# A change to a kernel

A Trainium2 kernel in raw Bass. Each change is traced through the code before it is run; then its result is given, and at the end why.

## The inputs

From the reference program:

~~~python
D_MODEL = 1024
BATCH = 1
SEQ = 256
DEPTH = 2
CHUNK = 64
D_FF = 4096
LN_EPS = 1e-5
NORM_EPS = 1e-6
H_A = 4
DK_A = 128
DV_A = 128
CONV_K = 4
A_QK = H_A * DK_A
A_V = H_A * DV_A
H_B = 4
D_B = 128
B_PREV = 8
REL_CLIP = 128
B_W = H_B * D_B
H_C = 8
HKV_C = 2
G_C = H_C // HKV_C
D_C = 64
WINDOW = 128
C_PREV = WINDOW // CHUNK
C_Q = H_C * D_C
C_KV = HKV_C * D_C
N_BRANCH = 3
IN_SPLITS = (A_QK, A_QK, A_V, H_A, H_A, A_V, B_W, B_W, B_W, C_Q, C_KV, C_KV)
D_IN = sum(IN_SPLITS)
N_EVEN = (DEPTH + 1) // 2
N_ODD = DEPTH // 2
EPS = 1e-6
ROPE_THETA = 10000.0
D_FF_2 = -(-(8 * D_MODEL) // (3 * 256)) * 256
CONV_WIDTH = D_MODEL // 2
POOL_WIDTH = D_MODEL - CONV_WIDTH
POOL_WINDOWS = (2, 4, 8, 16)
POOL_GROUP = POOL_WIDTH // len(POOL_WINDOWS)
SHORT_CONV_K = 3
EVEN_IN = 3 * CONV_WIDTH + POOL_WIDTH
HEAD_DIM = 64
NSA_WIDTH = D_MODEL // 2
NSA_HEADS = NSA_WIDTH // HEAD_DIM
NSA_KV_GROUPS = 2
GROUP_SIZE = NSA_HEADS // NSA_KV_GROUPS
KV_WIDTH = NSA_KV_GROUPS * HEAD_DIM
def setup_inputs(seed=0):
    out = dict(first_inputs(seed))
    for name, value in second_inputs(seed + 1).items():
        if name != "x":
            out[name + "_2"] = value
    return out
def setup_inputs(seed=0):
    import zlib
    import numpy as np
    out = dict(_drawn_inputs(seed))
    spreads = {}
    factors = {'b_in': 8.0,
     'a_log': 3.249,
     'gdn_norm_g': 8.0,
     'rel_bias': 8.0,
     'sinks': 8.0,
     'b_gate': 8.0,
     'q_norm_2': 8.0,
     'k_norm_2': 8.0,
     'cmp_pos_2': 6.027,
     'conf_dw_b_2': 7.311,
     'conf_ln_g_2': 4.925,
     'conf_ln_b_2': 8.0}
    for name, (base, spread) in spreads.items():
        noise = np.random.default_rng([zlib.crc32(name.encode()), seed]).standard_normal(out[name].shape)
        drawn = base * np.exp(spread * noise) if base else spread * noise
        out[name] = jnp.asarray(drawn.astype(out[name].dtype))
    for name, factor in factors.items():
        out[name] = (out[name] * factor).astype(out[name].dtype)
    return out
~~~

## The kernel

This version passes the check below. Parts that the changes do not touch are left out, as marked.

~~~python
from contextlib import ExitStack
import numpy as np
import concourse.bass as bass
from concourse import mybir
ALU = mybir.AluOpType
ACT = mybir.ActivationFunctionType
AX = mybir.AxisListType.X
F = mybir.dt.float32
R = mybir.dt.float32r
P = 128
T = 256
D = 1024
K = 1024
NEG = -1e30
ALPHA = 4.0 ** 0.25
KU = 2
UW = 520
# ... lines 18 to 24 stand in the diff
C_CMB = C_CM1 + 2 * 32
C_COS = C_CMB + 2 * 32
C_SIN = C_COS + 2 * 32
# ... lines 28 to 33 stand in the diff
    same = i // 64 == j // 64
    zero = np.zeros((P, P), np.float32)
    def level(s, a, b):
        return ((a // (2 * s) == b // (2 * s)) & (a % (2 * s) >= s) & (b % (2 * s) < s)).astype(np.float32)
    m = {
        "ident": (i == j).astype(np.float32),
        "flip": (i + j == P - 1).astype(np.float32),
        "tri": (same & (i <= j)).astype(np.float32),
# ... lines 42 to 55 stand in the diff
        out[:, n * P:(n + 1) * P] = m[name]
    pos = np.arange(T)
    n = np.arange(32)
# ... lines 59 to 61 left out
    for at, table in ((C_CM1, seen.astype(np.float32)), (C_CMB, np.where(seen, 0.0, NEG)),
                      (C_COS, np.cos(ang)), (C_SIN, np.sin(ang))):
# ... lines 64 to 85 left out
    def up(self, *events, by=1):
        self.count += by
        for event in events:
            self.value[event] = self.count
        return self.handle, by
class Signals:
# ... lines 92 to 102 left out
        "rel_g", "even_v", "even_a", "even_g",
        "odd_v", "odd_a", "odd_g",
# ... lines 105 to 111 stand in the diff
    def __getitem__(self, name):
        return self.every[name]
# ... lines 114 to 124 left out
        self.n, self.nk, self.src = n, src.shape[1], src
        self.used = ("unit", n)
    def place(self, slot, after):
        self.slot, self.after = slot, after
        self.h, self.l = slot
        self.hi_out, self.lo_out = (v[:, 0:self.nk, 0:self.src.shape[2]] for v in slot)
class Tiles:
# ... lines 132 to 135 left out
        self.CO = sb("CO", [P, NCONST])
# ... lines 137 to 153 left out
        def at(kb, name, shape, dt=F):
            n = 4
            for s in shape[1:]:
                n *= s
            off = int(kb * K)
            assert off + n <= room, (name, off + n, room)
            tile = nc.alloc_sbuf_tensor_at(name, shape, dt, offset=base + off)
            return tile[tuple(slice(None) for _ in shape)]
        self.cm = {n: self.CO[:, k * P:(k + 1) * P] for k, n in enumerate(CMAT)}
        self.half = {n: self.CO[:, C_HALF + 64 * k:C_HALF + 64 * k + 64] for k, n in enumerate(CHALF)}
        self.ident = self.cm["ident"]
# ... lines 165 to 167 left out
        self.SX = at(93.5, "SX", [P, 512])
# ... lines 169 to 182 left out
    def mixer1_tiles(self, at):
# ... lines 184 to 193 left out
        self.QP = at(37, "QP", [P, 12, 259])
        self.MG = at(37, "MG", [P, 2, D])
        self.GT = [at(45 + 2 * n, f"GT{n}", [P, 512]) for n in range(2)]
# ... lines 197 to 202 stand in the diff
        self.VN = at(91.5, "VN", [P, 512])
        self.W = {n: at(4 * i, f"g{n}", [P, 8, P]) for i, n in enumerate(("KBE", "VBT", "KDC", "UU"))}
# ... lines 205 to 211 left out
        self.sc = {n: self.SX[:, 272 + 8 * i:280 + 8 * i]
                   for i, n in enumerate(("BE", "T1", "T2", "T3", "GG", "GC", "RE", "EG", "ER", "Z1", "Z2"))}
        self.s2 = {n: v.rearrange("p (t h) -> p t h", t=2) for n, v in self.sc.items()}
# ... lines 215 to 220 stand in the diff
        self.RV = at(16, "RV", [P, 2, 512])
        self.CG = at(20, "CG", [P, 4, T])
# ... lines 223 to 258 left out
    def vector_table(self):
# ... lines 260 to 276 left out
        self.vec, self.staged, self.stage_loads = {}, [], []
# ... lines 278 to 297 left out
        self.small, self.small_loads = {}, []
# ... lines 299 to 303 left out
            c += w
        self.small_slot = {key: f"d_small{n}" for n, key, _, _ in self.small_loads}
# ... lines 306 to 312 stand in the diff
        self.e, self.k, self.s, self.counted, self.passed = e, k, s, counted, {}
    def wait_ge(self, name, event):
        sig = self.s[name]
        value = sig.value[event] if self.counted else 0
        if self.passed.get(name, 0) < value:
            self.passed[name] = value
            self.e.wait_ge(sig.handle, value)
    def wait_each(self, events):
        for name, event in events:
            self.wait_ge(name, event)
    def nothing(self, *args):
        pass
# ... lines 325 to 332 stand in the diff
    gd_apply = gd_applied = gd_state = gd_new = gd_out = gd_update = gd_sum = gd_norm = nothing
    even_begin = pooled = mixed = convolved = even_values = channels = even_part = nothing
# ... lines 335 to 338 left out
class TensorProgram(Program):
    def emptied(self, b):
        self.wait_each(b.emptied)
    def mm3(self, o, xh, xl, wh, wl, start, stop, flip=False):
# ... lines 343 to 349 left out
    def vectors(self, g, b):
        k, r = self.k, self.k.staged[g][0]
        self.wait_ge(f"d_stage{g}", "landed")
        self.wait_ge("d_ident", "landed")
        self.emptied(b)
        self.e.transpose(k.PS[:, b.n, 0:r], k.STG[g][0:r, :], k.ident[0:r, 0:r]).then_inc(*self.s["mm"].up(b.full))
    def turn(self, b, srcs, ready):
        k = self.k
        self.emptied(b)
        self.wait_ge("d_ident", "landed")
# ... lines 360 to 363 left out
    def rows_part(self, u, k0, t, parts, x, first, last):
        k = self.k
        self.wait_ge("lo", u.n)
        for kk in range(u.nk):
# ... lines 368 to 370 left out
            for off, width, bks in parts:
# ... lines 372 to 374 left out
                ins = self.mm3(k.PS[:, bks[t].n, 0:width], x.hi[:, kt, tsl(t)], x.lo[:, kt, tsl(t)],
                               u.h[:, kk, cs], u.l[:, kk, cs], st, sp)
# ... lines 377 to 386 stand in the diff
            for j in range(nt):
                if kt == 0:
                    self.emptied(bks[j])
                cs = tsl(j)
                ins = self.mm3(k.PS[:, bks[j].n, 0:T], x.hi[:, kt, :], x.lo[:, kt, :],
                               u.h[:, kk, cs], u.l[:, kk, cs], kt == 0, kt == 7, flip=True)
                ended = ([bks[j].full] if kt == 7 else []) + ([u.used] if kk == KU - 1 and j == nt - 1 else [])
                if ended:
                    ins.then_inc(*self.s["mm"].up(*ended))
# ... lines 396 to 398 left out
        for kk in range(KU):
# ... lines 400 to 423 left out
    def scores_c(self, A, bks):
# ... lines 425 to 431 left out
    def scores(self, A, b):
# ... lines 433 to 444 left out
    def att_turn(self, A, b):
# ... lines 446 to 451 left out
    def att_out(self, A, b):
# ... lines 453 to 460 left out
    def sums(self, l, pr, b):
# ... lines 462 to 499 left out
    def gd_products(self, l, j0, b):
# ... lines 501 to 504 left out
        for g in range(8):
            for c, r in enumerate(HALVES):
                cols = slice(P * (g // 4) + 64 * c, P * (g // 4) + 64 * c + 64)
# ... lines 508 to 614 left out
        ins = self.e.matmul(k.PS[:, b.n, j * T:j * T + T], k.DG[n % 8], k.ZC[:, j, i:i + T], start=i == 0, stop=i == 30)
# ... lines 616 to 692 left out
        t, nk = I.t, I.nk
# ... lines 694 to 721 left out
        for part, n in ([(part, n) for part in parts for n in range(2)] if t else
                        [(part, n) for n in range(2) for part in parts]):
# ... lines 724 to 747 left out
class ScalarProgram(Program):
# ... lines 749 to 759 left out
    def norm_stats(self, seq, t, eps):
# ... lines 761 to 764 left out
        self.e.activation(k.ST[:, o + 2:o + 3], k.ST[:, o + 1:o + 2], ACT.Sqrt, bias=k.eps[eps],
                          scale=1.0).then_inc(*self.s["ln_a"].up((seq, t)))
    def rms_stats(self, seq, t, rg, x_ready):
# ... lines 768 to 770 left out
        self.e.activation(k.HN[:, t, :], k.X[:, t, :], ACT.Square,
                          accum_out=k.ST[:, o:o + 1]).then_inc(*self.s["rms_a"].up((seq, t, "sq")))
        self.wait_ge("const_v", "eps")
        self.wait_ge("rms_a", (seq, t, "sq"))
        self.e.activation(k.ST[:, o + 1:o + 2], k.ST[:, o:o + 1], ACT.Sqrt, bias=k.eps[1e-6],
                          scale=1.0 / D).then_inc(*self.s["rms_a"].up((seq, t, "root")))
# ... lines 777 to 781 left out
    def softmax_start(self, A):
# ... lines 783 to 787 left out
        for h in range(len(A.hs)):
            ins = self.e.activation(A.pv[:, h, :], A.soft[:, h, :], ACT.Exp, bias=A.neg[:, h:h + 1], scale=A.scale,
                                    accum_out=A.sum[:, h:h + 1])
        ins.then_inc(*self.s["att_a"].up((A.id, "exp")))
    def att_turned(self, A, b):
        n = len(A.blocks) * P
        self.wait_ge("mm", b.full)
        self.e.activation(A.pt[:, 0:n], self.k.PS[:, b.n, 0:n], ACT.Copy).then_inc(*self.s["att_a"].up((A.id, "pt")))
    def split_out(self, event, b, nt, t0, t, hi, lo, rows=slice(0, P)):
        src = self.k.PS[rows, b.n, 0:nt * P].rearrange("p (k n) -> p k n", k=nt)
        self.wait_ge("mm", b.full)
        self.e.activation(hi[rows, t0:t0 + nt, tsl(t)], src, ACT.Copy).then_inc(*self.s["turn_hi"].up(event))
    def decays(self, l):
        k = self.k
        self.wait_ge("proj_v", (l, "ba", 1))
        self.e.activation(k.s2["BE"], k.BA[:, :, 0:4], ACT.Exp, scale=-1.0).then_inc(*self.s["gdn_a"].up((l, "be")))
        self.wait_ge(k.small_slot["a_log", l], "landed")
        self.e.activation(k.EA, k.small["a_log", l], ACT.Exp).then_inc(*self.s["gdn_a"].up((l, "ea")))
        self.wait_ge("gdn_v", (l, "abs"))
        self.e.activation(k.sc["T2"], k.sc["T2"], ACT.Exp, scale=-1.0).then_inc(*self.s["gdn_a"].up((l, "e1")))
    def z_gate(self, l, t):
# ... lines 809 to 811 left out
    def conv_in(self, l, j, b):
        k = self.k
        self.wait_ge("mm", b.full)
# ... lines 815 to 820 stand in the diff
            v = k.QX[:, j - 3:j + 1, :]
            self.wait_ge("gdn_v", (l, "cv", j))
            self.e.activation(v, v, ACT.Silu).then_inc(*self.s["gdn_a"].up((l, "qx", j // 4)))
    def square(self, l, pr):
# ... lines 825 to 827 left out
        if pr >= 2:
            self.wait_ge("mm", (l, "sums", pr - 2))
        self.e.activation((k.SS, k.VN)[pr % 2], src, ACT.Square).then_inc(*self.s["gdn_a"].up((l, "sq", pr)))
    def roots(self, l, b):
# ... lines 832 to 843 left out
    def gd_flipped(self, l, n, to, b):
        k = self.k
        self.wait_ge("mm", b.full)
        self.e.activation(k.WF[to], k.PS[:, b.n, :], ACT.Copy).then_inc(*self.s["gdn_a"].up((l, to)))
# ... lines 848 to 861 left out
    def gd_sum(self, l, t, ba, bb):
        k = self.k
        self.wait_ge("gdn_v", (l, "o", t))
        for h in range(4):
            ins = self.e.activation(k.WF["PW"][:, tsl(h)], k.WF[f"O{t}"][:, tsl(h)], ACT.Square,
                                    accum_out=k.tok["SQ"][:, 4 * t + h:4 * t + h + 1])
# ... lines 868 to 883 left out
    def mixed(self, g, b):
        k = self.k
        self.wait_ge("mm", b.full)
        self.e.activation(k.YTH[:, 4 + g, :], k.PS[:, b.n, 0:T], ACT.Copy,
                          scale=k.vec["pool_scale"][:, g:g + 1]).then_inc(*self.s["even_a"].up(("yh", 4 + g)))
# ... lines 889 to 921 left out
    def rotate(self, kind, t, h0, h1, normed, free):
# ... lines 923 to 929 left out
        self.e.activation(ms, ms, ACT.Sqrt, bias=k.eps[1e-6],
                          scale=1.0 / 64).then_inc(*self.s["odd_a"].up(("rroot", kind, t)))
# ... lines 932 to 999 left out
        c0 = i * 512
        self.wait_ge("mm", b.full)
        self.e.activation(I.pt[:, c0:c0 + 512], k.PS[:, b.n, :], ACT.Copy).then_inc(*self.s["odd_a"].up((I.id, "pt", i)))
    def conf_norm(self, t):
# ... lines 1004 to 1007 left out
        self.e.activation(k.ST[:, o:o + 1], k.ST[:, o + 7:o + 8], ACT.Sqrt, bias=k.eps[1e-6],
                          scale=1.0).then_inc(*self.s["odd_a"].up(("croot", t)))
# ... lines 1010 to 1018 left out
class VectorProgram(Program):
# ... lines 1020 to 1028 left out
    def vectors(self, g, b):
        k = self.k
        r, c0 = k.staged[g]
        self.wait_ge("mm", b.full)
        self.e.tensor_copy(k.VEC[:, c0:c0 + r], k.PS[:, b.n, 0:r]).then_inc(*self.s["vec"].up(g))
# ... lines 1034 to 1094 left out
    def key_query(self, l, part, j, b):
# ... lines 1096 to 1098 left out
        self.e.tensor_scalar(k.QK[:, 4 * part + j, :], k.PS[:, b.n, 0:T], k.vec[("qb", "kb")[part], l][:, j:j + 1],
                             128.0 ** -0.5 if part == 0 else 1.0, ALU.add,
                             ALU.mult).then_inc(*self.s["proj_v"].up((l, "qk", 4 * part + j)))
# ... lines 1102 to 1106 left out
    def kv_out(self, l, kb, vbs):
# ... lines 1108 to 1111 left out
        self.wait_ge("d_bias2", (l, "vc"))
# ... lines 1113 to 1120 left out
    def z_inputs(self, l, t, b0, b1):
        k = self.k
        self.wait_ge("mm", b1.full)
        self.wait_ge("d_bias0", (l, "za"))
        self.e.tensor_tensor(k.Z[:, t, 256:512], k.PS[:, b1.n, 0:256], k.GB[:, 0, 264:520], ALU.add)
        self.e.tensor_tensor(k.Z[:, t, 0:256], k.PS[:, b0.n, 8:264], k.GB[:, 0, 8:264],
# ... lines 1127 to 1154 stand in the diff
    def softmax_end(self, A):
        self.wait_ge("att_a", (A.id, "exp"))
        if A.sink is not None:
            self.e.tensor_tensor(A.sum, A.sum, A.es, ALU.add).then_inc(*self.s["att_v"].up((A.id, "sum")))
            self.wait_ge("att_v", (A.id, "sum"))
        self.e.reciprocal(A.rc, A.sum).then_inc(*self.s["att_v"].up((A.id, "rc")))
    def att_scale(self, A):
        self.wait_ge("att_v", (A.id, "rc"))
        self.e.tensor_tensor(A.pv, A.pv, over(A.rc, A.nk), ALU.mult).then_inc(*self.s["att_v"].up((A.id, "p")))
    def split_out(self, event, b, nt, t0, t, hi, lo, rows=slice(0, P)):
        src = self.k.PS[rows, b.n, 0:nt * P].rearrange("p (k n) -> p k n", k=nt)
        self.wait_ge("turn_hi", event)
        self.e.tensor_tensor(lo[rows, t0:t0 + nt, tsl(t)], src, hi[rows, t0:t0 + nt, tsl(t)].bitcast(F),
                             ALU.subtract).then_inc(*self.s["turn_lo"].up(event))
    def decays(self, l):
        k, sc, s2 = self.k, self.k.sc, self.k.s2
        up = self.s["gdn_v"].up
# ... lines 1172 to 1176 left out
        self.wait_ge(k.small_slot["dt_bias", l], "landed")
# ... lines 1178 to 1201 left out
        self.e.scalar_tensor_tensor(out=sc["T1"], in0=sc["T2"], scalar=2.0, in1=sc["T1"], op0=ALU.mult,
                                    op1=ALU.add).then_inc(*up((l, "soft")))
        self.wait_ge("gdn_v", (l, "soft"))
# ... lines 1205 to 1207 left out
    def conv_silu(self, l, j):
        k = self.k
# ... lines 1210 to 1219 stand in the diff
    def roots(self, l, b):
        k = self.k
        self.wait_ge("gdn_a", (l, "rs"))
        self.e.reciprocal(k.NR, k.NR).then_inc(*self.s["gdn_v"].up((l, "rn")))
    def gate_summed(self, l, b, free):
        k = self.k
        up = self.s["gdn_v"].up
# ... lines 1227 to 1230 left out
        self.e.tensor_tensor(f["B1"], k.s2["BE"], root[:, :, 4:8], ALU.mult).then_inc(*up((l, "b1")))
# ... lines 1232 to 1234 left out
        self.wait_ge("gdn_v", (l, "b1"))
# ... lines 1236 to 1267 left out
    def gd_lower(self, l, b1, b2):
        k = self.k
        kk = k.PS[:, b1.n, :].rearrange("p (g n) -> p g n", g=8)
# ... lines 1271 to 1288 left out
        self.e.tensor_tensor(k.W[to], k.W[to], heads(k.half["ident"], 8), ALU.add).then_inc(*self.s["gdn_v"].up((l, n, 0)))
# ... lines 1290 to 1328 left out
        self.e.tensor_tensor(o[r, :], k.PS[r, bb.n, :], o[r, :], ALU.add).then_inc(*self.s["gdn_v"].up((l, "o", t)))
    def gd_norm(self, l, t):
        k = self.k
        up = self.s["gdn_v"].up
# ... lines 1333 to 1391 left out
        c0 = C_CNT + 16 * g
# ... lines 1393 to 1409 left out
        cw = [k.vec["conva", i][:, j:j + 1] for i in range(3)]
# ... lines 1411 to 1436 left out
        up = self.s["odd_v"].up
# ... lines 1438 to 1469 left out
    def conv_tap(self, i, j):
        k = self.k
        cw = k.vec["dw", i][:, j:j + 1]
# ... lines 1473 to 1493 left out
        up = self.s["odd_v"].up
# ... lines 1495 to 1521 left out
        up = self.s["odd_v"].up
# ... lines 1523 to 1536 left out
    def odd_scale(self, I, i):
        k = self.k
        A = I.views[i]
# ... lines 1540 to 1549 left out
        self.e.tensor_tensor(A.pv, A.pv, over(A.rc, I.nk), ALU.mult).then_inc(*self.s["odd_v"].up((I.id, "p", i)))
# ... lines 1551 to 1555 left out
        up = self.s["odd_v"].up
# ... lines 1557 to 1565 left out
    def conf_back(self, t, b):
        k = self.k
        self.wait_ge("turn_hi", ("conf", t))
        self.e.tensor_tensor(k.OTL[:, 4:8, tsl(t)], k.ZS[:, :, tsl(t)], k.OTH[:, 4:8, tsl(t)].bitcast(F),
                             ALU.subtract).then_inc(*self.s["turn_lo"].up(("conf", t)))
# ... lines 1571 to 1577 stand in the diff
            self.e.dma_start(dst, src).then_inc(*self.s[f"d_stage{g}"].up("landed", by=16))
    def load_gb(self, n, g, b, free):
        k = self.k
        self.wait_each(free)
        self.e.dma_start(k.GB[:, 0, :], g.to_broadcast([P, D])).then_inc(*self.s["d_gb0"].up(n, by=16))
        self.e.dma_start(k.GB[:, 1, :], b.to_broadcast([P, D])).then_inc(*self.s["d_gb1"].up(n, by=16))
    def load_rg(self, n, g, off, free):
        self.wait_each(free)
        self.e.dma_start(self.k.RG[off], g.to_broadcast([P, D])).then_inc(*self.s["d_rg"].up(n, by=16))
    def rel_begin(self, l, free):
        k, a = self.k, self.k.a
        self.wait_each(free)
        self.e.dma_start(k.RBX[:, 64:256], a["rel_bias"][l]).then_inc(*self.s["d_rel"].up(l, by=16))
        self.wait_ge("d_rel", l)
        self.e.tensor_copy(k.RBX[:, 0:64], bcast(k.RBX[:, 64:65], 4, 64))
        self.e.tensor_copy(k.RBX[:, 256:384], bcast(k.RBX[:, 255:256], 4, 128)).then_inc(*self.s["rel_g"].up((l, "rows")))
        self.wait_ge("rel_g", (l, "rows"))
        self.e.dma_start(k.scratch[0:1536].rearrange("(h n) -> h n", h=4),
                         k.RBX[:, :]).then_inc(*self.s["d_rel_out"].up(l, by=16))
        self.wait_ge("d_rel_out", l)
        self.e.dma_start(k.YH[:, :, :], bass.AP(k.scratch.tensor, 0, [[1, P], [384, 4], [1, T]])).then_inc(
            *self.s["d_hankel"].up(l, by=16))
        self.e.dma_start(k.GB[:, 1, 0:512], bcast(a["b_in"][l:l + 1, 3080:3592], P, 512)).then_inc(
            *self.s["d_bias1"].up((l, "vb"), by=16))
        self.e.dma_start(k.GB[:, 1, 512:640], bcast(a["b_in"][l:l + 1, 4232:4360], P, 128)).then_inc(
# ... lines 1603 to 1608 stand in the diff
        self.e.tensor_tensor(k.YH[:, :, 0:P], k.YH[:, :, 0:P], heads(k.cm["pair"], 4),
                             ALU.add).then_inc(*self.s["rel_g"].up((l, "masked")))
    def z_gate(self, l, t):
# ... lines 1612 to 1614 left out
        self.wait_ge(k.small_slot["norm_g", l], "landed")
        self.e.tensor_tensor(zv, zv, heads(k.small["norm_g", l], 4), ALU.mult).then_inc(*self.s["gdn_g"].up((l, "z", t)))
    def gate_summed(self, l, b, free):
        k = self.k
        self.wait_ge("gdn_v", (l, "b2"))
        self.wait_each(free)
# ... lines 1621 to 1741 left out
        self.id, self.t, self.hs, self.nk, self.pv, self.scale = id, t, hs, nk, pv, scale
        self.sink = None
        self.max, self.neg, self.sum, self.rc, self.es = (at[:, 4 * n:4 * n + len(hs)] for n in range(5))
class Item:
    def __init__(self, k, n, t, hs):
        self.id, self.t, self.hs, self.nk = ("odd", n), t, hs, (t + 1) * P
# ... lines 1748 to 1750 left out
    def rows(self, h):
        return slice(64 * (h % 2), 64 * (h % 2) + 64)
    def score(self, bb, x, n):
        c0 = x * self.nk if self.t else (2 * x + n) * P
# ... lines 1755 to 1762 left out
    for _ in gen:
        pass
class Walk:
# ... lines 1766 to 1772 left out
        self.hooks, self.next, self.seq, self.turns, self.loads = [], "", 0, 0, 0
# ... lines 1774 to 1805 left out
    def free(self, u):
        if self.units is not None and (self.more or u.slot not in self.k.more_slots):
            self.slots.append((u.slot, [("mm", u.used)]))
# ... lines 1809 to 1852 left out
    def load_rg(self, g, off, free=()):
# ... lines 1854 to 1856 left out
    def rows(self, w, nk, c0, parts, x, order=None, first_n=2, last_n=2):
        wide = max(off + width for off, width, _ in parts)
        k0s = order or list(range(0, nk, KU))
        nu, g = len(k0s), 0
        if nu <= max(first_n, last_n):
            sizes = [nu]
        else:
            mid = nu - first_n - last_n
            sizes = [first_n] + [2] * (mid // 2) + [1] * (mid % 2) + [last_n]
        for size in sizes:
            held = [(k0, self.take(wsrc(w, k0, min(KU, nk - k0), c0, wide))) for k0 in k0s[g:g + size]]
            for t in range(2):
                for m, (k0, u) in enumerate(held):
                    if m == (len(held) - 1 if t == 0 else min(1, len(held) - 1)):
                        self.late()
                    self.e.rows_part(u, k0, t, parts, x, g == 0 and m == 0, g + m == nu - 1)
                    if t == 1:
# ... lines 1874 to 1885 stand in the diff
        seq = self.seq
        last_n = 4
# ... lines 1888 to 1899 left out
        bks = [self.bank(), self.bank()]
# ... lines 1901 to 1903 left out
        bks = [self.bank(), self.bank()]
        early = self.next == "x" or not ln
        for n, _ in enumerate(self.rows(w, nk, 512, [(0, 512, bks)], x, order, last_n=last_n)):
# ... lines 1907 to 1964 left out
    def pipeline(self, gens, fill, each):
        live = []
        gens = list(gens)
        while gens or live:
            new = [gens.pop(0)] if gens else []
            keep = []
            for n, g in enumerate(new + live):
                if n == len(new + live) - 1:
                    fill(each)
                try:
                    next(g)
                    keep.append(g)
# ... lines 1977 to 1982 stand in the diff
        if A.kind == "c":
            bks = [self.bank(), self.bank()]
# ... lines 1985 to 1991 left out
        else:
            b = self.bank()
            A.sv = k.PS[:, b.n, 0:nh * A.nk].rearrange("p (h n) -> p h n", h=nh)
# ... lines 1995 to 2003 stand in the diff
        e.att_turn(A, b)
        e.att_turned(A, b)
# ... lines 2006 to 2015 left out
        A = Attention(("b", l, n), t, hs, (t + 1) * P, None, k.SX[:, 24 * n:24 * n + 24], 1.0)
        A.kind, A.l = "b", l
        A.pv = k.PP[n % 2][:, 0:len(hs) * A.nk].rearrange("p (h n) -> p h n", h=len(hs))
        A.pt = k.PT[n % 2]
        A.q = lambda h: k.QK[:, h, tsl(t)]
        A.keys = lambda h: k.QK[:, 4 + h, 0:A.nk]
        A.v = lambda h, kt: k.VB[:, kt, tsl(h)]
        A.qk_ready, A.v_ready = [("proj_v", (l, "qk", 7))], [("proj_v", (l, "vb", 1))]
        A.blocks = [(i, kt) for i in range(len(hs)) for kt in range(t + 1)]
        A.out = lambda b, i: k.PS[:, b.n, tsl(i)]
        A.nt, A.t0 = len(hs), hs[0]
# ... lines 2027 to 2030 left out
        A = Attention(("c", l, n), t, hs, (t + 1) * P, None, k.SX[:, 24 * (n % 5):24 * (n % 5) + 24], 0.125)
        A.kind, A.l = "c", l
        A.pv = k.PP[n % 2][:, 0:nh * A.nk].rearrange("p (h n) -> p h n", h=nh)
        A.pt = k.PT[n % 2]
        A.q = lambda h: k.QC[64 * (h % 2):64 * (h % 2) + 64, h // 2, tsl(t)]
        A.keys = lambda h: k.KC[64 * (h % 2):64 * (h % 2) + 64, 0 if h // 4 == h % 2 else 1, 0:A.nk]
        A.v = lambda h, kt: k.VC[:, kt, (h // 4) * 64:(h // 4) * 64 + 64]
        A.qk_ready, A.v_ready = [("proj_v", (l, "kc2"))], [("proj_v", (l, "vc", 1))]
        A.blocks = [(i, kt) for kt in range(t + 1) for i in range(nh)]
        A.sink = k.small["sinks", l][:, hs[0]:hs[0] + nh]
        A.out = lambda b, i: k.PS[64 * (i % 2):64 * (i % 2) + 64, b.n, tsl(i // 2)]
        A.nt, A.t0 = nh // 2, hs[0] // 2
        return A
    def mixer1(self, l):
        k, e, a = self.k, self.e, self.a
        w_in = a["w_in"][l]
        self.end_slots()
        e.rel_begin(l, self.gb)
        bks = [self.bank(), self.bank()]
        run(self.rows(w_in, 8, 3080, [(0, 512, bks)], self.x, first_n=4))
# ... lines 2051 to 2053 left out
        for part, c0 in enumerate((2056, 2568)):
# ... lines 2055 to 2059 left out
        bks = [self.bank() for _ in range(4)]
# ... lines 2061 to 2065 left out
        for k0 in range(0, 8, KU):
# ... lines 2067 to 2076 left out
        todo = []
        def sums(pr):
# ... lines 2079 to 2081 left out
        def roots():
            e.roots(l, self.sum_bank)
            self.drop(self.sum_bank, ("gdn_a", (l, "rs")))
        def norms():
            return [lambda: e.square(l, 0), lambda: (sums(0), e.square(l, 1)), lambda: (sums(1), e.square(l, 2)),
                    lambda: (sums(2), e.square(l, 3)), lambda: (sums(3), roots())]
        def inputs_a():
# ... lines 2089 to 2097 stand in the diff
                        self.drop(b0[t], ("proj_v", (l, "ba", t)))
                    todo.append(lambda: e.decays(l))
# ... lines 2100 to 2106 stand in the diff
                    if part == 2:
# ... lines 2108 to 2116 stand in the diff
                    try:
# ... lines 2118 to 2124 stand in the diff
                for n, (t, hs) in enumerate([(0, [0, 1, 2, 3]), (1, [0, 1]), (1, [2, 3])])]
# ... lines 2126 to 2132 stand in the diff
            for half in range(2):
                g = [self.bank(), self.bank()]
                yield from self.rows(a["w_gate"][l], 8, n * D + half * 512, [(0, 512, g)], self.x)
# ... lines 2136 to 2139 left out
                yield from self.rows(a[f"w_br_{i}"][l], 4, half * 512, [(0, 512, y)], x)
                for t in range(2):
# ... lines 2142 to 2148 stand in the diff
            yield from branch("b", 1, Operand(*k.OH["b"], lambda kt, t: done["b"]))
            e.gate_bias(l, "a", 0, 1, [("gate_v", (l, "b", 1, 1, "m"))])
            yield from branch("c", 2, Operand(*k.OH["c"], lambda kt, t: done["c"]))
            for half in range(2):
                g = [self.bank(), self.bank()]
                yield from self.rows(a["w_gate"][l], 8, half * 512, [(0, 512, g)], self.x)
# ... lines 2155 to 2161 stand in the diff
        ot = {}
        self.delta(l, fill, ot, done["b"] + done["c"])
# ... lines 2164 to 2180 left out
    def delta(self, l, fill, ot, free):
# ... lines 2182 to 2193 left out
        b1, b2 = self.bank(), self.bank()
# ... lines 2195 to 2204 left out
        b1, b2 = self.bank(), self.bank()
# ... lines 2206 to 2219 left out
        for n, sz in enumerate((2, 4, 8, 16, 32)):
# ... lines 2221 to 2226 left out
            b1 = self.bank() if sz < 32 else None
# ... lines 2228 to 2269 left out
    def mixer_even(self):
# ... lines 2271 to 2273 left out
        todo = []
# ... lines 2275 to 2282 left out
        bks = [self.bank(), self.bank()]
        run(self.rows(w, 8, 1536, [(0, 512, bks)], self.x, first_n=4))
# ... lines 2285 to 2293 left out
        for part in (1, 2, 0):
# ... lines 2295 to 2306 left out
    def mixer_odd(self):
# ... lines 2308 to 2331 left out
        def fill(n):
            for _ in range(n):
                next(cpe, None)
        def project(c0, wd, first_n=2):
# ... lines 2336 to 2338 left out
        bks = project(512, 512, 4)
# ... lines 2340 to 2343 left out
        bks = project(1024, 280)
# ... lines 2345 to 2354 left out
        for part, c0 in ((1, 1816), (0, 1304)):
# ... lines 2356 to 2369 left out
        bks = [self.bank(), self.bank()]
        for n, _ in enumerate(self.rows(w, 8, 0, [(0, 512, bks)], self.x)):
# ... lines 2372 to 2419 left out
        def item(n, t, hs):
            I = Item(k, n, t, hs)
# ... lines 2422 to 2465 left out
        small = [compressed(n) for n in range(4)]
# ... lines 2467 to 2556 left out
~~~

## The check

Each version is built for the chip and then run in the instruction-level simulator with its race detector on. The run must end, and the outputs must be finite and agree with the reference within bounds. A version can fail by a data race, a semaphore race, a deadlock, NaN or inf, wrong values, a read of memory that it has not written, or a refusal by the build. The simulator fills memory that was never written with NaN and refuses most reads of bytes that still belong to an earlier tile.

## Change 1, to the kernel above

~~~diff
--- before.py
+++ after.py
@@ -18,7 +18,7 @@
 RAW = 4
 SPL = 6
 LEAD = 4
-CMAT = ["ident", "flip", "tri", "rev", "pair", "causal", "ali1", "ali0"]
+CMAT = ["ident", "flip", "tri", "rev", "pair", "causal"]
 CHALF = ["ident", "strict", "decay", "m1", "t1", "t2", "t4", "t8", "t16", "t32"]
 C_HALF = len(CMAT) * P
 C_CM1 = C_HALF + len(CHALF) * 64
@@ -28,6 +28,8 @@
 C_CNT = C_SIN + 2 * 32
 C_ONE = C_CNT + 4 * 16
 NCONST = C_ONE + P
+C_ALI = NCONST
+NTABLE = C_ALI + 8 * 2 * P
 def shape_constants():
     i = np.arange(P)[:, None]
     j = np.arange(P)[None, :]
@@ -42,14 +44,16 @@
         "rev": (same & (i > j)).astype(np.float32),
         "pair": np.where((i < 64) & (j < 64), NEG, 0.0) + zero,
         "causal": np.where(j <= i, 0.0, NEG) + zero,
-        "ali0": np.where((i < 64) & (j >= 64), -NEG, abs(i - j)) + zero,
-        "ali1": np.where((i >= 64) & (j < 64), -NEG, abs(P + i - j)) + zero,
     }
     a, b = i % 64, np.arange(64)[None, :]
     half = {"ident": a == b, "strict": a > b, "decay": np.where(a >= b, 0.0, NEG), "m1": level(1, a, b)}
     for s in (1, 2, 4, 8, 16, 32):
         half[f"t{s}"] = level(s, b, a)
-    out = np.zeros((P, NCONST), np.float32)
+    out = np.zeros((P, NTABLE), np.float32)
+    near = np.where((i < 64) & (j >= 64), -NEG, abs(i - j))
+    before = np.where((i >= 64) & (j < 64), -NEG, abs(P + i - j))
+    for h in range(8):
+        out[:, C_ALI + 2 * P * h:C_ALI + 2 * P * h + 2 * P] = -8.0 * 2.0 ** -(h + 1) * np.concatenate([before, near], 1)
     for n, name in enumerate(CHALF):
         out[:, C_HALF + 64 * n:C_HALF + 64 * n + 64] = half[name]
     for n, name in enumerate(CMAT):
@@ -105,7 +109,7 @@
     ]
     LOADS = (["d_raw%d" % n for n in range(RAW)] + ["d_x0", "d_x1", "d_ident", "d_const", "d_gb0", "d_gb1", "d_rg"]
              + ["d_small%d" % n for n in range(10)] + ["d_stage%d" % n for n in range(3)]
-             + ["d_rel", "d_rel_out", "d_hankel", "d_bias0", "d_bias1", "d_bias2", "d_pool", "d_w1_0", "d_w1_1", "d_w2"]
+             + ["d_rel", "d_rel_out", "d_hankel", "d_ali", "d_bias0", "d_bias1", "d_bias2", "d_pool", "d_w1_0", "d_w1_1", "d_w2"]
              + ["d_tok%d" % n for n in range(4)] + ["d_pair%d" % n for n in range(4)] + ["d_out"])
     def __init__(self, make):
         self.every = {n: Signal(n, make("s_" + n)) for n in self.COMPUTE + self.LOADS}
@@ -197,6 +201,7 @@
         self.QX = at(49.5, "QX", [P, 12, T])
         self.OH = {i: [at(61.5 + 8 * n + 4 * m, f"O{i}{m}", [P, 4, T], R) for m in range(2)]
                    for n, i in enumerate("abc")}
+        self.ALB = at(61.5, "ALB", [P, 8, 2 * P])
         self.GTA = at(69.5, "GTA", [P, 2, D])
         self.Z = at(85.5, "Z", [P, 2, 512])
         self.SS = at(89.5, "SS", [P, 512])
@@ -215,6 +220,7 @@
         self.EA = self.SX[:, 368:372]
         self.NR = self.SX[:, 376:392]
         self.EX = self.SX[:, 400:432]
+        self.SK = self.SX[:, 488:496]
         self.tok = {n: self.SX[:, 432 + 8 * i:440 + 8 * i] for i, n in enumerate(("B1", "B2", "B3", "RQ", "RQ2", "SQ", "RT"))}
     def even_tiles(self, at):
         self.YTH, self.YTL = at(0, "YTH", [P, 8, T], R), at(8, "YTL", [P, 8, T], R)
@@ -306,7 +312,7 @@
 class Idle:
     def step(self, *args, **kw):
         return self
-    matmul = transpose = activation = tensor_tensor = tensor_scalar = scalar_tensor_tensor = step
+    matmul = transpose = activation = tensor_tensor = tensor_scalar = scalar_tensor_tensor = tensor_tensor_reduce = step
     tensor_copy = tensor_reduce = bn_stats = bn_aggr = reciprocal = memset = dma_start = then_inc = wait_ge = step
 class Program:
     def __init__(self, e, k, s, counted):
@@ -325,8 +331,8 @@
     begin = load = cut = vectors = turn = turn_split = load_gb = load_rg = store = nothing
     rows_part = cols_part = kv_part = residual = keep_stats = norm_stats = norm_apply = rms_stats = nothing
     silu_gate = hidden = rel_begin = value_b = key_query = query_c = kv_out = kv_swap = kv_swapped = nothing
-    decays = z_gate = z_inputs = conv_in = conv_silu = square = sums = roots = nothing
-    scores = scores_c = alibi = softmax_start = softmax_end = att_scale = att_turn = att_turned = att_out = split_out = nothing
+    decays = z_gate = z_inputs = conv_in = conv_first = conv_silu = square = sums = roots = nothing
+    scores = scores_c = sinks = alibi = softmax_start = softmax_end = att_scale = att_turn = att_turned = att_out = split_out = nothing
     gate_bias = gate = branch_out = branch_a_out = gate_a = nothing
     gate_sums = gate_summed = gd_rows = gd_decay = gd_turn = gd_keys = gd_values = gd_products = gd_lower = nothing
     gd_flip = gd_flipped = gd_base = level_mask = level_first = level_mid = level_second = level_add = nothing
@@ -377,10 +383,10 @@
         ended = ([u.used] if t == 1 else []) + ([bks[t].full for _, _, bks in parts] if last else [])
         if ended:
             ins.then_inc(*self.s["mm"].up(*ended))
-    def cols_part(self, u, k0, nt, bks, x):
+    def cols_part(self, u, k0, kks, nt, bks, x):
         k = self.k
         self.wait_ge("lo", u.n)
-        for kk in range(KU):
+        for kk in kks:
             kt = k0 + kk
             self.wait_each(x.ready(kt, 0))
             self.wait_each(x.ready(kt, 1))
@@ -815,6 +821,11 @@
         self.wait_ge("vec", 2)
         self.e.activation(k.QP[:, j, 3:259], k.PS[:, b.n, 0:T], ACT.Identity,
                           bias=k.vec["qkv", l][:, j:j + 1]).then_inc(*self.s["proj_a"].up((l, "q", j)))
+    def conv_first(self, l, j):
+        k = self.k
+        self.wait_ge("proj_a", (l, "q", j))
+        self.e.activation(k.QX[:, j, :], k.QP[:, j, 3:259], ACT.Copy,
+                          scale=k.vec["conv", l, 3][:, j:j + 1]).then_inc(*self.s["proj_a"].up((l, "tap", j)))
     def conv_silu(self, l, j):
         k = self.k
         if j % 4 == 3:
@@ -1127,28 +1138,28 @@
                              ALU.add).then_inc(*self.s["proj_v"].up((l, "z", t)))
         self.e.tensor_tensor(k.BA[:, t, :], k.PS[:, b0.n, 0:8], k.GB[:, 0, 0:8],
                              ALU.add).then_inc(*self.s["proj_v"].up((l, "ba", t)))
+    def sinks(self, l):
+        k = self.k
+        self.wait_ge(k.small_slot["sinks", l], "landed")
+        self.e.tensor_scalar(k.SK, k.small["sinks", l], 8.0, None, ALU.mult).then_inc(*self.s["att_v"].up((l, "sk")))
     def alibi(self, A, bks):
         k = self.k
-        a0 = CMAT.index("ali1") * P
-        al = k.CO[:, a0:a0 + 2 * P] if A.t else k.CO[:, a0 + P:a0 + 2 * P]
         self.wait_ge("mm", bks[1].full)
-        self.wait_ge("d_const", "landed")
+        self.wait_ge("d_ali", A.l)
+        self.wait_ge("att_v", (A.l, "sk"))
         for n, h in enumerate(A.hs):
-            ins = self.e.scalar_tensor_tensor(out=A.soft[:, n, :], in0=al, scalar=-8.0 * 2.0 ** -(h + 1),
-                                              in1=A.sv[n], op0=ALU.mult, op1=ALU.add)
+            ins = self.e.tensor_tensor_reduce(out=A.soft[:, n, :], in0=k.ALB[:, h, 2 * P - A.nk:2 * P], in1=A.sv[n], scale=1.0,
+                                              scalar=k.SK[:, h:h + 1], op0=ALU.add, op1=ALU.max, accum_out=A.max[:, n:n + 1])
         ins.then_inc(*self.s["att_v"].up((A.id, "ali")))
     def softmax_start(self, A):
-        self.wait_each(A.soft_ready)
-        self.e.tensor_reduce(A.max, A.soft, AX, ALU.max).then_inc(*self.s["att_v"].up((A.id, "max")))
         if A.sink is not None:
-            self.wait_ge("att_v", (A.id, "max"))
-            self.wait_ge(self.k.small_slot["sinks", A.l], "landed")
-            self.e.scalar_tensor_tensor(out=A.max, in0=A.max, scalar=A.scale, in1=A.sink, op0=ALU.mult,
-                                        op1=ALU.max).then_inc(*self.s["att_v"].up((A.id, "max2")))
-            self.wait_ge("att_v", (A.id, "max2"))
-            self.e.tensor_scalar(A.neg, A.max, -1.0, None, ALU.mult).then_inc(*self.s["att_v"].up((A.id, "neg")))
-            self.e.tensor_tensor(A.es, A.sink, A.max, ALU.subtract).then_inc(*self.s["att_v"].up((A.id, "es")))
+            self.wait_ge("att_v", (A.id, "ali"))
+            self.e.tensor_scalar(A.neg, A.max, -A.scale, None, ALU.mult).then_inc(*self.s["att_v"].up((A.id, "neg")))
+            self.wait_ge("att_v", (A.id, "neg"))
+            self.e.tensor_tensor(A.es, A.sink, A.neg, ALU.add).then_inc(*self.s["att_v"].up((A.id, "es")))
         else:
+            self.wait_each(A.soft_ready)
+            self.e.tensor_reduce(A.max, A.soft, AX, ALU.max).then_inc(*self.s["att_v"].up((A.id, "max")))
             self.wait_ge("att_v", (A.id, "max"))
             self.e.tensor_scalar(A.neg, A.max, -A.scale, None,
                                  ALU.mult).then_inc(*self.s["att_v"].up((A.id, "neg")))
@@ -1210,10 +1221,10 @@
         cw = [k.vec["conv", l, i][:, j:j + 1] for i in range(4)]
         self.wait_ge("proj_a", (l, "q", j))
         self.wait_ge("rel_g", (l, "pad"))
-        self.e.tensor_scalar(k.QX[:, j, :], k.QP[:, j, 3:259], cw[3], None,
-                             ALU.mult).then_inc(*self.s["gdn_v"].up((l, "cv", j, 0)))
+        self.wait_ge("proj_a", (l, "tap", j))
         for i in range(3):
-            self.wait_ge("gdn_v", (l, "cv", j, i))
+            if i:
+                self.wait_ge("gdn_v", (l, "cv", j, i))
             self.e.scalar_tensor_tensor(out=k.QX[:, j, :], in0=k.QP[:, j, i:i + T], scalar=cw[i], in1=k.QX[:, j, :],
                                         op0=ALU.mult, op1=ALU.add).then_inc(
                                             *self.s["gdn_v"].up((l, "cv", j, i + 1), *([(l, "cv", j)] if i == 2 else [])))
@@ -1571,7 +1582,7 @@
 class GpsimdProgram(Program):
     def begin(self):
         k = self.k
-        self.e.dma_start(k.CO[:, P:], k.a["consts"][:, P:]).then_inc(*self.s["d_const"].up("landed", by=16))
+        self.e.dma_start(k.CO[:, P:], k.a["consts"][:, P:NCONST]).then_inc(*self.s["d_const"].up("landed", by=16))
         for n, key, dst, src in k.small_loads:
             self.e.dma_start(dst, src).then_inc(*self.s[f"d_small{n}"].up("landed", by=16))
         for g, dst, src in k.stage_loads:
@@ -1603,6 +1614,8 @@
             *self.s["d_bias2"].up((l, "vc"), by=16))
         self.e.dma_start(k.GB[:, 0, 0:520], bcast(a["b_in"][l:l + 1, 1536:2056], P, 520)).then_inc(
             *self.s["d_bias0"].up((l, "za"), by=16))
+        self.e.dma_start(k.ALB.rearrange("p h n -> p (h n)"), a["consts"][:, C_ALI:NTABLE]).then_inc(
+            *self.s["d_ali"].up(l, by=16))
         self.e.memset(k.QP[:, :, 0:3], 0.0).then_inc(*self.s["rel_g"].up((l, "pad")))
         self.wait_ge("d_hankel", l)
         self.wait_ge("d_const", "landed")
@@ -1874,12 +1887,14 @@
                         self.free(u)
                     yield
             g += size
-    def cols(self, w, c0, nt, bks, x):
+    def cols(self, w, c0, nt, bks, x, steps=1):
         for k0 in range(0, 8, KU):
             u = self.take(wsrc(w, k0, KU, c0, nt * P))
-            self.e.cols_part(u, k0, nt, bks, x)
-            self.free(u)
-            yield
+            for n in range(steps):
+                self.e.cols_part(u, k0, range(n * KU // steps, (n + 1) * KU // steps), nt, bks, x)
+                if n == steps - 1:
+                    self.free(u)
+                yield
     def out_rows(self, w, nk, x, scale, ln, order=None):
         e = self.e
         self.seq += 1
@@ -1977,6 +1992,22 @@
                 except StopIteration:
                     pass
             live = [g for g in keep if g not in new] + new
+    def attend(self, gens, fill):
+        gens, ended, turned = list(gens), None, None
+        while gens or ended or turned:
+            new = gens.pop(0) if gens else None
+            if new:
+                next(new)
+            fill(1)
+            if turned:
+                next(turned)
+            fill(1)
+            if new:
+                next(new)
+            if ended:
+                next(ended)
+            turned, ended = ended, new
+            fill(1)
     def attention(self, A, n, hi, lo, done):
         k, e = self.k, self.e
         nh = len(A.hs)
@@ -1995,9 +2026,10 @@
             e.scores(A, b)
             A.soft, A.soft_ready = A.sv, [("mm", b.full)]
         e.softmax_start(A)
-        e.softmax_end(A)
         if A.kind == "b":
             self.drop(b, ("att_a", (A.id, "exp")))
+        yield
+        e.softmax_end(A)
         e.att_scale(A)
         yield
         b = self.bank()
@@ -2089,9 +2121,7 @@
             for part in (0, None, 1, 2):
                 if part is None:
                     b0, b1 = [self.bank(), self.bank()], [self.bank(), self.bank()]
-                    for n, _ in enumerate(self.rows(w_in, 8, 1536, [(0, 264, b0), (264, 256, b1)], self.x)):
-                        if n % 2:
-                            yield
+                    yield from self.rows(w_in, 8, 1536, [(0, 264, b0), (264, 256, b1)], self.x)
                     for t in range(2):
                         e.z_inputs(l, t, b0[t], b1[t])
                         self.drop(b1[t], ("proj_v", (l, "z", t)))
@@ -2100,7 +2130,7 @@
                     todo.append(lambda: (e.z_gate(l, 0), e.z_gate(l, 1)))
                     continue
                 bks = [self.bank() for _ in range(4)]
-                yield from self.cols(w_in, 512 * part, 4, bks, self.x)
+                yield from self.cols(w_in, 512 * part, 4, bks, self.x, steps=2)
                 for j in range(4 * part, 4 * part + 4):
                     e.conv_in(l, j, bks[j % 4])
                     self.drop(bks[j % 4], ("proj_a", (l, "q", j)))
@@ -2108,9 +2138,11 @@
                         todo.insert(2 * (j - 8), lambda j=j: e.conv_silu(l, j))
                     else:
                         todo.append(lambda j=j: e.conv_silu(l, j))
+                for j in range(4 * part, 4 * part + 4):
+                    e.conv_first(l, j)
                 if part == 1:
                     todo.extend(norms())
-        state = {"gen": inputs_a(), "spent": False}
+        state = {"gen": inputs_a(), "spent": False, "steps": 0, "every": 2}
         def fill(n):
             for _ in range(n):
                 if not state["spent"]:
@@ -2118,7 +2150,8 @@
                         next(state["gen"])
                     except StopIteration:
                         state["spent"] = True
-                if todo:
+                state["steps"] += 1
+                if todo and state["steps"] % state["every"] == 0:
                     todo.pop(0)()
         done = {"b": [], "c": []}
         gens = [self.attention(self.attention_b(l, n, t, hs), n, *k.OH["b"], done["b"])
@@ -2126,7 +2159,8 @@
         gens += [self.attention(self.attention_c(l, n + 3, t, hs), n + 3, *k.OH["c"], done["c"])
                  for n, (t, hs) in enumerate([(0, [0, 1, 2, 3]), (0, [4, 5, 6, 7]), (1, [0, 1]), (1, [2, 3]),
                                               (1, [4, 5]), (1, [6, 7])])]
-        self.pipeline(gens, fill, 1)
+        e.sinks(l)
+        self.attend(gens, fill)
         while not state["spent"]:
             fill(1)
         def branch(i, n, x):
@@ -2142,7 +2176,7 @@
                     e.branch_out(l, i, half, t, y[t])
                     self.drop(y[t], ("gate_v", (l, i, half, t, "m")))
                     self.gate_free[t] = [("gate_v", (l, i, half, t, "m")) if i == "b" else ("gate_g", (l, i, half, t))]
-        self.gate_free = [[], []]
+        self.gate_free = [[("gdn_v", (l, "cv", 11))], [("gdn_v", (l, "cv", 11))]]
         e.gate_bias(l, "b", 1, 1, [("proj_v", (l, "vc", 1))])
         e.gate_bias(l, "c", 2, 0, [("proj_v", (l, "ba", 1))])
         def others():
@@ -2155,7 +2189,7 @@
                 for t in range(2):
                     e.gate_a(l, half, t, g[t])
                     self.drop(g[t], ("gate_v", (l, "a", half, t, "g")))
-        state["gen"], state["spent"] = others(), False
+        state["gen"], state["spent"], state["every"] = others(), False, 1
         fill(1)
         while todo:
             fill(1)
~~~

### Trace

1. The diff, in order.
- CMAT loses `ali1` and `ali0`, and C_HALF becomes 768. The `consts` table grows past NCONST by 8·256 columns at C_ALI.
- Semaphore `d_ali` is added.
- `ALB` [P,8,256] is placed at 61.5 KiB, and `SK` at SX columns 488:496.
- Idle and the `nothing` lists gain names.
- `cols_part` takes `kks`.
- `conv_first` (ScalarE) writes QX. `conv_silu` drops its own first product.
- `sinks`, a fused `alibi`, and a new `softmax_start`.
- `begin` loads P:NCONST, and `rel_begin` loads ALB.
- `cols` gets `steps`. `attend` replaces `pipeline`, and `attention` yields once more.
- The z rows yield every time, todo is popped every second step, and `gate_free` starts from `cv 11`.

2. Constants. CO is [P, NCONST] and `k.CO[:, P:]` now receives `[:, P:NCONST]`, so the shapes match. The old `al` was ali1|ali0 for t=1 and ali0 for t=0. The new slice `2 * P - A.nk:2 * P` gives before|near for nk=256 and near for nk=128. The factor -8·2^-(h+1) is folded in. The masked entry is -4e30 at h=0 and about -3e28 at h=7, all finite in fp32. No printed line still indexes `ali0` or `ali1`.

3. ALB's bytes. It takes 8·256·4 = 8192 B, so 61.5 to 69.5. OH["a"] is two tiles of 4 KiB at 61.5 and 65.5: an exact overlay. QX ends at 61.5 and GTA starts at 69.5. Could OH["a"] be written while `alibi` still reads ALB? `self.delta(l, fill, ot, done["b"] + done["c"])` is emitted after `attend`, and takes the outputs of every c item as its free list. Each such output follows that item's exp, hence its `neg`, hence its `ali`.
On the load side, the DMA sits behind `self.wait_each(free)` with the GB events. For l=1, layer 0's readers lie before that normalisation. Whether a weight slot or a staging tile shares these bytes is in omitted lines. Every ALB read follows `wait_ge("d_ali", A.l)`, raised by 16 on that same DMA.

4. SK. The `tok` tiles end at 432+56 = 488, so 488:496 is clear of BE..Z2, EA, NR, EX and the attention columns 0:120. `sinks` writes it after its load landed; `alibi` waits for `(A.l, "sk")`.

5. Arithmetic. Before: max2 = max(0.125·max, sink), neg = -max2, es = sink-max2. Now the accumulator starts from SK = 8·sink, `neg` = -0.125·max(8·sink, scores), and `es` = sink + neg. These are equal. `neg` waits for `ali`, the increment on the last head's instruction; VectorE is strict FIFO, so earlier heads' accumulators are behind it. `es` waits for `neg`. Events `max` and `max2` of c items have no printed waiter left.
Operands: in0 in SBUF, in1 the scores, and one [P,1] pointer scalar. At most one tensor input comes from PSUM, which is what the Trainium skill's PSUM page asks. The Trainium skill does not say how the reduce form takes its seed; the call's own names are consistent with an initial value.

6. The convolution. `conv_first` writes QX[j] from QP columns 3:259 after `(l, "q", j)`, and raises `tap`. `conv_silu` waits for `tap` before tap i=0, which reads QX. Event `("cv", j, 0)` is gone, but `if i:` skips that wait. The pad bytes 0:3 are read only by VectorE, after `pad`. The vector `conv` column is covered: ScalarE has already waited for `vec` 2, the last of three staged groups. A per-partition scale with Copy is also used in `mixed`.

7. `cols` with steps=2: kks are range(0,1) then range(1,2). `u.used` is raised at kk=1, j=3 only, and `free` follows at n=1. kt=0 empties the banks in the first step; kt=7 raises `full` in the last. With steps=1 the range is 0..1 as before.

8. Now `attend`. Nine items give 9+2 = 11 trips and 33 fills. Each item gets four `next` calls: two as new, one as ended, one as turned. The printed yields are after softmax_start and after att_scale; the remaining ones lie in omitted lines. `attend` catches no StopIteration, so a final yield must stand there; this cannot be read.

9. Buffer reuse under `attend`. PP[n%2]: item n-2's transposes are emitted as `ended` in trip n-1, and item n's scores in trip n. `alibi` waits for those scores on `mm`; matmuls complete in order, so the transposes have finished. For b items, exp waits through `neg` on the same chain. PT[n%2]: att_out of n-2 is in trip n, att_turn of n in trip n+1, and ScalarE waits for the latter. SX slot n%5 returns after five items, whose softmax_end has already waited for exp. Banks: at most four for projections plus two for c scores, of eight.

10. Can `gate_free` deadlock? GT (45..49) and MG (37..45) overlay QP (37..49.14), so the gate must follow the last convolution. If a gate were emitted before conv_silu(11), VectorE would wait for its own later work. Count: `inputs_a` yields 8 (part 0), 8 (z rows: four units, two t), 8 and 8, so 32. The 33rd `next` ends it, exactly the last fill of `attend`.
Pops on even steps: conv 0-3 at 10, 12, 14, 16; decays and z_gate at 18 and 20; step 25 adds conv 4-7 and five norms; conv 4-7 go at 26, 28, 30, 32. Step 33 inserts conv 8-11 at 0, 2, 4, 6: [c8, n0, c9, n1, c10, n2, c11, n3, n4], no pop.

11. Then `every` = 1. Fills 1 to 7 pop through c11. Branch b's gate rows yield on calls 1 to 8, and the gate comes at call 9. So conv_silu(11) is emitted two fills earlier on VectorE, and its `tap` earlier still on ScalarE. No cycle forms. ScalarE's QP reads are also covered: cv 11 waited for tap 11.

12. Semaphore races: `d_ali` has one increment per layer, and layer 1's DMA lies behind layer 0's use. `proj_a` gains increments from ScalarE alone in the printed lines.

13. Weighing: no printed line gives a fault. What stays open is unseen: the last yield of `attention`, and earlier tenants of ALB's bytes. The riskiest new access is ALB over OH["a"], closed by the `d_ali` wait and the free list of `delta`. The GT overlay is closed by the cv 11 wait, with emission at fill 7 against 9. The forecast is a pass.

Verdict before the run: it passes the check (chance of passing: 75 in 100).

### Result

The version passed the check. It also gave the right result on a Trainium2 chip.

## Why change 1 passed

A near version failed with a data race:

~~~text
RaceCondition: Single-core race (core 0)
WRITE(GT1_84) without proper synchronization with prior op READ(QP_81) which is DVE instruction #369, but this WRITE is only synchronized with DVE instructions through #368.
[cut]
~~~

From that version to this one:

~~~diff
--- before.py
+++ after.py
@@ -2177,5 +2177,5 @@
                     self.drop(y[t], ("gate_v", (l, i, half, t, "m")))
                     self.gate_free[t] = [("gate_v", (l, i, half, t, "m")) if i == "b" else ("gate_g", (l, i, half, t))]
-        self.gate_free = [[], []]
+        self.gate_free = [[("gdn_v", (l, "cv", 11))], [("gdn_v", (l, "cv", 11))]]
         e.gate_bias(l, "b", 1, 1, [("proj_v", (l, "vc", 1))])
         e.gate_bias(l, "c", 2, 0, [("proj_v", (l, "ba", 1))])
~~~

The tightest place is the overlay of the gate tiles on the convolution input. `self.QP = at(37, "QP", [P, 12, 259])` holds 12·259·4 = 12432 bytes from 37 KiB; GT1 spans 47 to 49 KiB, so it covers the tail of QP column 9, all of 10 and most of 11.

The near version set `self.gate_free = [[], []]`. Its message names a WRITE of GT1 and a READ of QP by DVE instruction #369, with the write ordered only through #368. The pair is in the message; that #369 is a tap of one of the last convolutions, most likely j = 11, is likely only. The writer's engine is not printed.

The line that keeps it right is `[("gdn_v", (l, "cv", 11))]`, once per t. That event is raised by the tap with `i == 2` of j = 11, the last QP read in the VectorE queue, which is strict FIFO. With it alone changed, the race was gone.

Deciding rule, from the message: a write must be ordered after the read's own instruction. Emitting the convolution earlier in the program was not enough: the near version emitted it in the same order and raced.

The kernel before the change also had the empty lists. Printed lines do not show what ordered GT1 there; likely another wait reached far enough while `fill` popped `todo` on every call.

The trace in hindsight. The forecast was right. Steps 10 and 11 decided it: they name the GT over QP overlay and the cv 11 wait.

The emission count holds: c11 is seventh in `todo`, so it leaves at fill 7, against the gate at call 9. That shows the wait cannot block itself; it does not order the memory, which the wait does.

Step 8 rested on left-out yields of `attention`, step 3 on left-out tenants of ALB's bytes, and step 9's bank total on left-out drops; that total also omits the bank taken before `e.att_turn(A, b)`. The pass settles these for this build and simulator run, and the separate chip run gave the right result. Step 5's reading of the accumulator's seed is not settled by it: `neg` enters both the exp and `es`, and cancels in the softmax.

To carry over. When work that reads a buffer is deferred behind a slower queue of tasks, check that every tile overlaid on that buffer waits for the completion of its last reader, not merely that it is emitted later.
